# A change to a kernel

A Trainium2 kernel in raw Bass. Each change is traced through the code before it is run; then its result is given, and at the end why.

## The inputs

From the reference program:

~~~python
D_MODEL = 1024
BATCH = 1
SEQ = 512
DEPTH = 1
HEAD_DIM = 64
A_Q_HEADS = 8
A_KV_HEADS = 2
A_WINDOW = 128
B_GROUPS = ((128, 1), (512, 4), (2048, 16))
B_HEADS_PER_GROUP = 8
A_WIDTH = A_Q_HEADS * HEAD_DIM
B_WIDTH = B_HEADS_PER_GROUP * HEAD_DIM
N_BRANCHES = 2
N_BUCKETS = 32
MAX_DISTANCE = 1024
REL_HEADS = A_Q_HEADS + len(B_GROUPS) * B_HEADS_PER_GROUP
PROJ_SIZES = (A_WIDTH, A_KV_HEADS * HEAD_DIM, A_KV_HEADS * HEAD_DIM,
              len(B_GROUPS) * B_WIDTH, len(B_GROUPS) * B_WIDTH, len(B_GROUPS) * B_WIDTH,
              A_WIDTH, B_WIDTH, N_BRANCHES * D_MODEL)
IN_WIDTH = sum(PROJ_SIZES)
EPS = 1e-6
NEG_INF = -1e30
DEPTH_2 = 2
D_MIX = D_MODEL
A_HEADS = 4
A_WIDTH_2 = A_HEADS * HEAD_DIM
A_CHUNK = 128
B_HEADS = 8
B_DK = 64
B_DV = 64
B_WIDTH_2 = B_HEADS * B_DV
B_CONV = 4
B_CHUNK = 64
C_HEADS = 4
C_DK = 32
C_DV = 64
C_KEY = C_HEADS * C_DK
C_WIDTH = C_HEADS * C_DV
C_RANK = 16
C_TAU = 16.0
C_CHUNK = 64
D_FF = 2816
EPS_2 = 1e-5
def setup_inputs(seed=0):
    out = dict(first_inputs(seed))
    for name, value in second_inputs(seed + 1).items():
        if name != "x":
            out[name + "_2"] = value
    return out
def setup_inputs(seed=0):
    import zlib
    import numpy as np
    out = dict(_drawn_inputs(seed))
    spreads = {}
    factors = {'norm_gain': 8.0,
     'q_norm_a': 8.0,
     'k_norm_a': 8.0,
     'q_norm_b': 8.0,
     'k_norm_b': 8.0,
     'sink_a': 8.0,
     'b_merge': 8.0,
     'sgu_ln_g_2': 8.0,
     'sgu_ln_b_2': 58.326,
     'sgu_b_2': 3.52,
     'gdn_norm_g_2': 2.719,
     'gla_gate_up_2': 3.661,
     'gla_gate_b_2': 8.0,
     'gla_norm_g_2': 5.053}
    for name, (base, spread) in spreads.items():
        noise = np.random.default_rng([zlib.crc32(name.encode()), seed]).standard_normal(out[name].shape)
        drawn = base * np.exp(spread * noise) if base else spread * noise
        out[name] = jnp.asarray(drawn.astype(out[name].dtype))
    for name, factor in factors.items():
        out[name] = (out[name] * factor).astype(out[name].dtype)
    return out
~~~

## The kernel

This version passes the check below. Parts that the changes do not touch are left out, as marked.

~~~python
from contextlib import ExitStack
import numpy as np
import concourse.bass as bass
from concourse import mybir
F32 = mybir.dt.float32
F32R = mybir.dt.float32r
ALU = mybir.AluOpType
ACT = mybir.ActivationFunctionType
AXX = mybir.AxisListType.X
P = 128
TOK = 512
D = 1024
KT = D // P
DFF = 2816
FT = DFF // P
LAYERS = 2
ALPHA = (2.0 * LAYERS) ** 0.25
# ... lines 18 to 22 left out
UP = 2 * FT // 2
DOWN = 2 * KT
INP = 14
OUTP = KT // 2
PER = 2 * UP + 2 * DOWN + INP + OUTP
OFF_UP1, OFF_DN1 = 0, UP
OFF_IN = UP + DOWN
OFF_OUT = OFF_IN + INP
# ... lines 31 to 36 stand in the diff
ORDER = (0, 2, 1, 3)
VW = (128, 256, 256, 256)
PROJ = 22
GATE0 = PROJ
# ... lines 41 to 64 left out
def slots():
    steps = [(6, 7), (8, 9), (10, 11)] + [(12 + 3 * i, 13 + 3 * i, 14 + 3 * i) for i in range(13)]
    share, last = {}, {0: -5, 1: -5, 2: -4, 3: -3, 4: -2, 5: -1}
    for n, tiles in enumerate(steps):
# ... lines 69 to 100 left out
def const_columns():
    at, parts = {}, []
# ... lines 103 to 136 left out
PK_LN, PK_CONV, PK_GN, PK_LAN, PK_ALOG, PK_DT, PK_GB, PK_UP = 0, 48, 96, 97, 98, 99, 100, 104
# ... lines 138 to 142 left out
SIGNALS = {
    "mean_matrix_set": "1 / D is written",
    "apart_pe": "nobody waits for these three: such an increment stands between a wait and",
    "apart_dve": "an instruction that is to carry no wait of its own",
    "apart_pool": "(the same, on GpSimd)",
    "columns_set": "VectorE has set the constant columns",
    "consts_in": "constants",
    "bias_consts_in": "constants of the bias rows",
    "x_in": "the input",
    "rel_in": "relative position table",
    "first_params_in": "first block's parameters",
    "layer_params_in": "a layer's parameters",
    "spatial_params_in": "a layer's spatial gating parameters",
    "stored": "the output is in DRAM",
# ... lines 157 to 173 stand in the diff
    "conv_first": "first tap (ScalarE)",
    "conv_tap": "a further tap (VectorE)",
    "conv_silu": "silu of two tiles",
    "head_square": "squares of a tile",
    "head_ms": "each head's mean square",
    "head_std": "root",
    "head_rstd": "reciprocal",
    "head_normed": "normed tile",
    "gla_logits": "gate logits",
    "gla_pe": "TensorE: scores, keys by token, state increments, outputs",
    "gla_gate_act": "ScalarE: steps of the gates",
# ... lines 185 to 269 left out
def program(nc, stream, pk, sg, consts, bias_consts, rel, p1, x_in, out):
    with ExitStack() as ctx:
# ... lines 272 to 275 left out
        def sb(name, kb, shape, dt=F32):
            return nc.alloc_sbuf_tensor_at(name, shape, dt, offset=OFS + int(kb * K1))
# ... lines 278 to 282 left out
        xh = sb("xh", 64, [P, KT, TOK], F32R)
        xl = sb("xl", 80, [P, KT, TOK], F32R)
        hh = sb("hh", 96, [P, FT, TOK], F32R)
        hl = sb("hl", 140, [P, FT, TOK], F32R)
        silu_t = sb("sg_t", 184, [P, 2, TOK])
# ... lines 288 to 296 stand in the diff
        qT, kT, vT = qkv[:, 0:4, :], qkv[:, 4:8, :], qkv[:, 8:12, :]
        kN = sb("kN", 120, [P, PAIRS, NCH, CH])
        vN = sb("vN", 128, [P, PAIRS, NCH, CH])
# ... lines 300 to 328 left out
        oA = sb("oA", 128, [P, 2, TOK])
        stat = sb("stat", 132, [P, 4, 6])
        mv = sb("mv", 132.125, [P, 4, 2])
# ... lines 332 to 342 stand in the diff
        vg = sb("vg", 112, [P, 4, TOK])
        bias_wide = sb("btw", 120, [P, 8, 384])
        group_out = sb("og", 132, [P, 4, 4, TOK])
# ... lines 346 to 368 left out
        def C(name):
            a, w = CONST_AT[name]
            return const[:, a:a + w]
        sel = C("sel").rearrange("p (a b) -> p a b", a=PAIRS)
        seln = C("seln").rearrange("p (a b) -> p a b", a=2)
        def bc(v, n=NCH):
            return v.unsqueeze(1).to_broadcast([P, n, v.shape[1]])
        def col(v):
            return v.unsqueeze(2).to_broadcast([P, v.shape[1], CH])
        def chunks(v):
            return v.rearrange("p (c t) -> p c t", t=CH)
# ... lines 380 to 387 stand in the diff
        def n_evac(l, p, off):
            n = (min(off, OFF_DN1) + (max(off - OFF_IN, 0) if off <= OFF_DN2 else OFF_DN2 - OFF_IN)) // 2
            if p:
                n += max(min(off, OFF_IN) - OFF_DN1, 0) // 2 + max(off - OFF_DN2, 0) // 2
            return l * (E0_PER + p * 2 * KT) + BASE_E + n
        def c_no(l, off):
            return l * PER + BASE + off
        def eps_col(name):
            k = ("eps_ln", "eps2", "eps_l2").index(name)
            return cols[:, k:k + 1]
        IN_ROWS, IN_CQK, IN_CV, IN_AU, IN_AV, IN_CR, IN_Z = range(6, 13)
        def in_products_pe(l, pe, chunk_t, chunk_n, ready):
            te = nc.tensor
            for j in range(INP):
                pe.wait_ge(evac[j % 2], n_evac(l, j % 2, OFF_IN) + j // 2)
# ... lines 403 to 408 left out
                if j == IN_CQK:
                    pe.wait_ge(evac[0], n_evac(l, 0, OFF_IN) + IN_ROWS // 2 + 1)
                    te.matmul(ps[:, 4, :], params[64:80, PK_UP:PK_UP + P], rows[64:80, :], start=True, stop=True).then_inc(s["gla_logits"], 1)
# ... lines 412 to 420 left out
        def in_products_act(l, act, round_chunk):
# ... lines 422 to 424 left out
            for j in range(INP):
                p = j % 2
                n = c_no(l, OFF_IN) + j
                act.wait_ge(s["chunk_used"], n + 1)
                if j in into:
# ... lines 430 to 434 left out
                    ac.activation(dst[:, :, :], src, fn).then_inc(evac[p], 1)
                if j < 6:
                    for k in range(2):
                        t = 2 * j + k
                        ac.activation(qkv[:, t, :], ps[:, 2 * p + k, :], ACT.Copy, scale=params[:, PK_CONV + 4 * t + 3:PK_CONV + 4 * t + 4]).then_inc(s["conv_first"], 1)
# ... lines 440 to 456 left out
                if j == IN_CR:
                    act.wait_ge(s["spatial_dve"], l * 16 + 8)
                    ac.activation(sgt[:, :], mv[:, :, 1], ACT.Sqrt, bias=eps_col("eps2")).then_inc(s["spatial_std"], 1)
        def gates_act(l, act):
            ac = nc.scalar
            act.wait_ge(s["gla_logits"], l + 1)
            ac.activation(la[:, :], ps[:, 4, :], ACT.Abs, bias=params[:, PK_GB:PK_GB + 1]).then_inc(s["gla_gate_act"], 1)
            act.wait_ge(evac[0], n_evac(l, 0, OFF_IN) + IN_ROWS // 2 + 1)
# ... lines 465 to 560 left out
        def norm_squares(act, tiles, n0, first=False, t0=0):
# ... lines 562 to 565 left out
        def norm_roots(act, tiles, n0, scale, eps, first=False, t0=0):
# ... lines 567 to 577 left out
        def heads_norm_pe(pe, n_tiles, n0, first=False):
# ... lines 579 to 584 left out
        def heads_norm_dve(dve, tiles, factors, n0, then=None, first=False):
# ... lines 586 to 787 left out
        def mixer_pool(l, pool):
            gp = nc.gpsimd
# ... lines 790 to 816 left out
        def mixer_dve(l, dve):
# ... lines 818 to 891 left out
            def by_token(v):
                return v[:, :, :].rearrange("p c a -> p a c").unsqueeze(3).to_broadcast([P, PAIRS, NCH, CH])
# ... lines 894 to 912 left out
            for c in range(NCH):
# ... lines 914 to 916 left out
                ve.tensor_tensor(unew[:, :, :], u_own[:, :, c, :], ps[:, 0, 0:256].rearrange("p (a t) -> p a t", t=CH), ALU.add).then_inc(s["rec_unew"], 1)
# ... lines 918 to 924 left out
                ve.tensor_tensor(state[:, (c + 1) % 2], tmp[:, 0, 0:256].rearrange("p (a t) -> p a t", t=CH), ps[:, 3, 0:256].rearrange("p (a t) -> p a t", t=CH),
                                 ALU.add).then_inc(s["rec_state"], 1)
# ... lines 927 to 932 left out
        def own(v, r):
# ... lines 934 to 950 left out
        def rest(pool, n, p):
            pool.wait_ge(s["chunk_hi"], n + 1)
            pool.wait_ge(s["chunk_lo"], n)
            nc.gpsimd.tensor_tensor(wl[:, p, :], raw[:, p, :], wh[:, p, :].bitcast(F32), ALU.subtract).then_inc(s["chunk_lo"], 1)
        def block1_pool(pool):
            gp = nc.gpsimd
            pool.dma_start(rel_table[0:32, :], rel).then_inc(s["rel_in"], 16)
            pool.dma_start(params1[:, :], p1).then_inc(s["first_params_in"], 16)
            for k in range(KT):
                pool.wait_ge(s["h_tile_hi"], k + 1)
                gp.tensor_tensor(xl[:, k, :], h_new[:, k % 4, :], xh[:, k, :].bitcast(F32), ALU.subtract).then_inc(s["h_tile_lo"], 1)
# ... lines 962 to 976 left out
            for pr in range(PAIRS):
                pool.wait_ge(s["y_weighted"], 4 * pr + 4)
                gp.tensor_tensor(group_out[:, 1, pr, :], group_out[:, 1, pr, :], group_out[:, 2, pr, :], ALU.add).then_inc(s["y_sum"], 1)
                pool.wait_ge(s["y_sum"], 2 * pr + 1)
                gp.tensor_tensor(group_out[:, 1, pr, :], group_out[:, 1, pr, :], group_out[:, 3, pr, :], ALU.add).then_inc(s["y_sum"], 1)
                for b in range(2):
                    k = 2 * pr + b
                    pool.wait_ge(s["y_hi"], k + 1)
                    gp.tensor_tensor(yl[:, 4 * b + pr, :], group_out[:, b, pr, :], yh[:, 4 * b + pr, :].bitcast(F32), ALU.subtract).then_inc(s["y_lo"], 1)
            for f in range(4):
                pool.wait_ge(s["merge_hi"], f + 1)
# ... lines 988 to 994 stand in the diff
            def first_chunk(p):
                act.wait_ge(landed[p], 16)
                ac.activation(wh[:, p, :], raw[:, p, :], ACT.Copy).then_inc(s["chunk_hi"], 1)
            act.wait_ge(s["x_in"], 16)
            for k in range(KT):
                if k >= 4:
                    act.wait_ge(s["ms_x"], k - 3)
                ac.activation(bsq[:, X_SLOT[k % 4], :], x[:, k, :], ACT.Square).then_inc(s["sq_x"], 1)
# ... lines 1003 to 1005 left out
            ac.activation(bsq[:, 2, :], ps[:, 5, :], ACT.Sqrt, bias=eps_col("eps_l2")).then_inc(s["rms_x"], 1)
            first_chunk(1)
            for k in range(KT):
                act.wait_ge(s["h_tile"], k + 1)
                ac.activation(xh[:, k, :], h_new[:, k % 4, :], ACT.Copy).then_inc(s["h_tile_hi"], 1)
            def copy_out(j):
                c, t = divmod(j, 2)
                kind, a = tile_kind(j)
                act.wait_ge(s["chunk_used"] if t else s["tile_done"], c + 1)
                src = ps[:, j % 2, :]
                if kind == "v":
                    w, col = VW[ORDER[a // 4]], v_col(a)
                    ac.activation(vg[:, 2 * t:2 * t + 2, col:col + w], src[:, 0:2 * w].rearrange("p (a b) -> p a b", a=2), ACT.Copy).then_inc(s["tile_copied"], 1)
                elif kind == "z":
                    if a == 6:
                        act.wait_ge(s["qk_normed"], len(QK))
                    ac.activation(gate_tile(a), src, ACT.Copy).then_inc(s["tile_copied"], 1)
                else:
# ... lines 1024 to 1026 left out
                    if kind == "q":
                        ac.activation(back(bsq[:, m % 2, :]), tiled(src, r), ACT.Square).then_inc(s["qk_square"], 1)
                        ac.activation(back(qg[:, q_slot(a), :]), tiled(src, r), ACT.Copy).then_inc(s["tile_copied"], 1)
                    else:
                        ac.activation(own(bsq[:, m % 2, :], r), view(src, r), ACT.Square).then_inc(s["qk_square"], 1)
                        ac.activation(own(kg[:, k_slot(a), :], r), view(src, r), ACT.Copy).then_inc(s["tile_copied"], 1)
            def roots(i):
                for m in (2 * i, 2 * i + 1):
# ... lines 1035 to 1037 left out
                    ac.activation(bsq[:, 2 + m % 2, :], ps[:, 2 + m % 2, :], ACT.Sqrt, bias=eps_col("eps_l2")).then_inc(s["qk_std"], 1)
# ... lines 1039 to 1060 left out
            for g in range(4):
                act.wait_ge(s["stat_ps"], g + 1)
                ac.activation(tiled(stat_rows[0:8, g, :], VIEW[g]), back(ps[0:8, 2 + g, :]), ACT.Copy).then_inc(s["stat_max"], 1)
# ... lines 1064 to 1070 left out
            ac.activation(shared[0:8, 0, :], shared[0:8, 0, :], ACT.Exp, bias=params1[0:8, P1_SINK:P1_SINK + 1]).then_inc(s["stat_exp"], 1)
# ... lines 1072 to 1106 left out
        def block1_dve(dve, rest_chunk):
# ... lines 1108 to 1128 left out
            def normed(m):
                kind, a = tile_kind(QK[m])
                first = a < 4
# ... lines 1132 to 1237 left out
        def block1_pe(pe):
# ... lines 1239 to 1253 left out
            def features(n, kk, rh, rl, dst, w0, width, block):
                p = n % 2
                steps = [(w, r, k) for k in range(kk) for w, r in ((wh, rh), (wh, rl), (wl, rh))]
# ... lines 1257 to 1267 left out
                            mm.then_inc(s["chunk_used"] if t else s["tile_done"], 1)
# ... lines 1269 to 1291 left out
                                        mm.then_inc(s["chunk_used"] if t else s["tile_done"], 1)
# ... lines 1293 to 1299 left out
                                    mm.then_inc(s["chunk_used"] if t else s["tile_done"], 1)
# ... lines 1301 to 1371 left out
            def h_tile(n, t):
                mm = features(n, KT, lambda k: xh[:, k, :], lambda k: xl[:, k, :], ps[:, 2 * (n % 2) + t, :], t * P, P, 256)
                if t:
                    mm.then_inc(s["chunk_used"], 1)
# ... lines 1376 to 1395 left out
            for f in range(4):
# ... lines 1397 to 1411 left out
                mm.then_inc(s["chunk_used"], 1)
                n += 3
            for j in range(4):
# ... lines 1415 to 1426 left out
                mm.then_inc(s["chunk_used"], 1)
                n += 1
        @block.sync
        def _(sp):
            sp.dma_start(x[:, :, :], x_in).then_inc(s["x_in"], 16)
            sp.dma_start(raw[:, 0, :], stream[0]).then_inc(landed[0], 16)
            sp.dma_start(const[:, :], consts).then_inc(s["consts_in"], 16)
            sp.dma_start(raw[:, 1, :], stream[1]).then_inc(landed[1], 16)
            sp.dma_start(bias_cst[:, :], bias_consts).then_inc(s["bias_consts_in"], 16)
            with sp.Fori(1, N_CHUNKS // 2) as i:
                for p in range(2):
# ... lines 1438 to 1446 stand in the diff
            gp = nc.gpsimd
            def hidden_rest(l, w, i):
                n = l * 22 + w * 11 + i + 1
# ... lines 1450 to 1482 stand in the diff
            ac = nc.scalar
            def round_chunk(n, p):
                act.wait_ge(landed[p], (n - p) * 8 + 16)
                act.wait_ge(s["chunk_used"], n - 1)
                ac.activation(wh[:, p, :], raw[:, p, :], ACT.Copy).then_inc(s["chunk_hi"], 1)
            def up(l, w, i, off):
                n = c_no(l, off) + i * 2
                act.wait_ge(s["chunk_used"], n + 1)
                act.wait_ge(evac[1], n_evac(l, 1, off) + i)
                ac.activation(silu_t[:, :, :], ps[:, 0:2, :], ACT.Silu).then_inc(evac[0], 1)
                round_chunk(n + 2, 0)
# ... lines 1494 to 1537 stand in the diff
            def rest_chunk(n, p):
                dve.wait_ge(s["chunk_hi"], n + 1)
                ve.tensor_tensor(wl[:, p, :], raw[:, p, :], wh[:, p, :].bitcast(F32), ALU.subtract).then_inc(s["chunk_lo"], 1)
            def up(l, w, i, off):
                n = c_no(l, off) + i * 2
                rest_chunk(n + 2, 0)
                dve.wait_ge(s["chunk_used"], n + 2)
                dve.wait_ge(evac[0], n_evac(l, 0, off) + i + 1)
# ... lines 1546 to 1579 stand in the diff
            dve.memset(cols[:, 2:3], EPS_L2).then_inc(s["columns_set"], 1)
            dve.memset(exp_a[:, :], 0.0).then_inc(s["columns_set"], 1)
            dve.wait_ge(s["columns_set"], 4)
            dve.sem_inc(s["level_t"], 8)
            block1_dve(dve, rest_chunk)
            with dve.Fori(0, LAYERS) as l:
                dve.wait_ge(s["chunk_lo"], c_no(l, OFF_UP1) + 2)
                dve.sem_inc(s["apart_dve"], 1)
                with dve.Fori(0, UP // 2) as i:
# ... lines 1589 to 1610 stand in the diff
                with dve.Fori(0, UP // 2) as i:
# ... lines 1612 to 1619 stand in the diff
            te = nc.tensor
            def accumulate(dst, ks, wslice, rh, rl, start, stop):
                steps = []
                for k in ks:
                    steps += [(wh, rh, k), (wh, rl, k), (wl, rh, k)]
                for m, (w, r, k) in enumerate(steps):
                    mm = te.matmul(dst, wslice(w, k), r(k), start=(start and m == 0), stop=(stop and m == len(steps) - 1))
                return mm
            def chunk_t(l, off, i, p, cols=256, order=range(KT), ready=None):
                n = c_no(l, off) + i
                pe.wait_ge(s["chunk_lo"], n + 1)
                if ready:
# ... lines 1632 to 1637 left out
                    mm.then_inc(s["chunk_used"], 1)
# ... lines 1639 to 1643 left out
                mm.then_inc(s["chunk_used"], 1)
            def chunk_n(l, off, i, p):
                n = c_no(l, off) + i
                pe.wait_ge(s["chunk_lo"], n + 1)
                for t in range(4):
                    steps = [(xx, w, k) for k in range(KT) for xx, w in ((xh, wh), (xl, wh), (xh, wl))]
                    dst = ps[:, 2 * p + t // 2, 256 * (t % 2):256 * (t % 2) + 256]
                    for m, (a, w, k) in enumerate(steps):
                        mm = te.matmul(dst, a[:, k, t * P:(t + 1) * P], w[:, p, k * 256:(k + 1) * 256],
                                       start=(m == 0), stop=(m == len(steps) - 1))
                mm.then_inc(s["chunk_used"], 1)
            def up(l, w, i, off, ready=None):
                for p in range(2):
# ... lines 1657 to 1680 stand in the diff
            with pe.Fori(0, LAYERS) as l:
                up(l, 0, 0, OFF_UP1, normed(l, 0))
                with pe.Fori(1, UP // 2) as i:
                    up(l, 0, i, OFF_UP1)
# ... lines 1685 to 1700 stand in the diff
                    up(l, 1, i, OFF_UP2)
# ... lines 1702 to 1709 stand in the diff
    return w.reshape(k // P, P, n // cols, cols).transpose(2, 1, 0, 3).reshape(n // cols, P, k // P * cols)
def pad(c):
    out = np.zeros(c.shape[:2] + (2048,), c.dtype)
    out[:, :, :c.shape[2]] = c
# ... lines 1714 to 1719 left out
def layer_chunks(a, l):
# ... lines 1721 to 1725 left out
    order = [blocks(w[:, c:c + 256], 256) for c in (512, 768, 1024, 1280, 1536, 1792)]
# ... lines 1727 to 1775 left out
def lay_out(a):
    parts = first_chunks(a)
# ... lines 1778 to 1802 left out
~~~

## The check

Each version is built for the chip and then run in the instruction-level simulator with its race detector on. The run must end, and the outputs must be finite and agree with the reference within bounds. A version can fail by a data race, a semaphore race, a deadlock, NaN or inf, wrong values, a read of memory that it has not written, or a refusal by the build. The simulator fills memory that was never written with NaN and refuses most reads of bytes that still belong to an earlier tile.

## Change 1, to the kernel above

~~~diff
--- before.py
+++ after.py
@@ -31,6 +31,8 @@
 OFF_UP2 = OFF_OUT + OUTP
 OFF_DN2 = OFF_UP2 + UP
 K1 = 1024
+EARLY, LATE = (0, 1, 2, 3, 4, 6), (5, 7)
+X_ORDER = (0, 1, 2, 3, 5, 4, 7, 6)
 VIEW = (1, 1, 4, 4)
 HALF = (128, 64, 64, 64)
 WIDE = (True, True, False, False)
@@ -157,17 +159,26 @@
     "chunk_hi": "ScalarE has rounded a chunk to its hi part",
     "chunk_lo": "a chunk's lo part is written",
     "chunk_used": "TensorE is through with a chunk",
-    "x_parts_even": "an even tile of x and its parts are written",
-    "x_parts_odd": "an odd tile's",
+    "x_parts_early": "a tile of x's parts, of those VectorE subtracts",
+    "x_parts_late": "and of those GpSimd subtracts",
     "hidden_hi": "two hidden tiles' hi parts",
     "hidden_lo": "and their lo parts",
     "z_sum": "the running sum of z over tiles",
-    "ln_mean": "mean",
-    "ln_centred": "a centred tile",
-    "ln_square": "its square",
-    "ln_var": "added to the variance",
-    "ln_std": "root",
-    "ln_rstd": "reciprocal",
+    "ln_shift": "the mean of the first four tiles",
+    "ln_shifted": "a tile less that mean",
+    "ln_square": "a shifted tile's square",
+    "ln_square_sum": "added to the sum of squares",
+    "out_early": "the last but one tile of the mixer's product is in PSUM",
+    "out_early_x": "and added to x",
+    "ln_mean": "mean of the shifted tiles, over all partitions",
+    "ln_mean_sb": "and in SBUF",
+    "ln_columns": "mean and mean square by token",
+    "ln_column": "VectorE's steps on these columns",
+    "ln_std": "root by token",
+    "ln_diagonal": "1 / std on the diagonal",
+    "ln_rstd": "1 / std over all partitions",
+    "ln_centred": "a tile centred by VectorE",
+    "ln_centred_pool": "and by GpSimd",
     "ln_scaled": "a tile times gain / std",
     "ln_x": "ScalarE has written a tile of x",
     "ln_hi": "its hi part",
@@ -288,9 +299,10 @@
         hidden = sb("hf", 188, [P, 2, TOK])
         zacc = sb("zacc", 184, [P, TOK])
         zn = sb("zn", 96, [P, KT, TOK])
-        sq = sb("sq", 112, [P, 4, TOK])
-        rstd = sb("rstd", 192, [P, TOK])
-        std = sb("std", 194, [P, TOK])
+        sqacc = sb("sqa", 186, [P, TOK])
+        sqt = sb("sqt", 188, [P, 2, TOK])
+        diag = sb("diag", 192, [P, 4, P])
+        lncol = sb("lncol", 194, [P, 4, 4])
         const = sb("cst", 196, [P, NC])
         params = sb("pkt", 196 + NC * 4 / K1 + 0.03125, [P, NPK])
         qkv = sb("qkv", 96, [P, 12, TOK])
@@ -332,11 +344,13 @@
         sgt = sb("sgt", 132.25, [P, 4])
         gtA = sb("gtA", 132.5, [P, NCH])
         cols = sb("cols", 206.25, [P, 8])
+        exp_root = cols[:, 7:8]
         ps = nc.alloc_psum_tensor("ps", [P, 8, TOK], F32)
         Xb = qkv[:, 8:12, :].rearrange("p a (c t) -> p a c t", t=CH)
         oT = qkv[:, 8:12, :]
         bk = qkv[:, 4:8, :].rearrange("p a (c t) -> p a c t", t=CH)
         nwT, u_own = Tm, LT
+        shift_ps, mean_ps, col_ps, rstd_ps = (ps[:, b, :] for b in (4, 5, 6, 7))
         sgw = sgp[:, SG_W:SG_W + 512].rearrange("p (h i) -> p h i", i=P)
         qg = sb("qg", 96, [P, 4, TOK])
         kg = sb("kg", 104, [P, 4, TOK])
@@ -380,8 +394,13 @@
         landed = [sem("landed0"), sem("landed1")]
         evac = [sem("evac0"), sem("evac1")]
         s = {name: sem(name) for name in SIGNALS}
-        xr = [s["x_parts_even"], s["x_parts_odd"]]
+        xr = [s["x_parts_early"], s["x_parts_late"]]
         block = ctx.enter_context(nc.Block())
+        def parts(k):
+            return xr[k in LATE]
+        def parts_at(l, w, k):
+            own = LATE if k in LATE else EARLY
+            return (l * 3 + w) * len(own) + own.index(k) + 1
         BASE_E = (BASE - MERGE0) // 2
         E0_PER = (OFF_DN1 + OFF_DN2 - OFF_IN) // 2
         N_CHUNKS = BASE + LAYERS * PER + 2
@@ -988,7 +1007,7 @@
                 gp.tensor_tensor(merge_l[:, 2 * f:2 * f + 2, :], merge[:, 2, :, :], merge_h[:, 2 * f:2 * f + 2, :].bitcast(F32), ALU.subtract).then_inc(s["merge_lo"], 1)
             for k in range(KT):
                 pool.wait_ge(s["x1_hi"], k + 1)
-                gp.tensor_tensor(xl[:, k, :], x[:, k, :], xh[:, k, :].bitcast(F32), ALU.subtract).then_inc(xr[k % 2], 1)
+                gp.tensor_tensor(xl[:, k, :], x[:, k, :], xh[:, k, :].bitcast(F32), ALU.subtract).then_inc(parts(k), 1)
         X_SLOT = (0, 1, 3, 5)
         def block1_act(act, round_chunk):
             ac = nc.scalar
@@ -1438,9 +1457,9 @@
                     sp.wait_ge(s["chunk_lo"], i * 2 + p - 1)
                     sp.dma_start(raw[:, p, :], stream[bass.ds(i * 2 + p, 1)].rearrange("a p n -> (a p) n")).then_inc(landed[p], 16)
             for m in range(4):
-                k = 4 * (m % 2) + m // 2
-                sp.wait_ge(s["ln_x"], 24 * LAYERS - KT + 2 * m + 2)
-                sp.dma_start(out[:, k:k + 3:2, :], x[:, k:k + 3:2, :]).then_inc(s["stored"], 16)
+                k = 2 * m
+                sp.wait_ge(s["ln_x"], 24 * LAYERS - KT + max(X_ORDER.index(k), X_ORDER.index(k + 1)) + 1)
+                sp.dma_start(out[:, k:k + 2, :], x[:, k:k + 2, :]).then_inc(s["stored"], 16)
             sp.wait_ge(s["stored"], 4 * 16)
         @block.gpsimd
         def _(pool):
@@ -1450,33 +1469,39 @@
                 pool.wait_ge(s["hidden_hi"], n)
                 gp.tensor_tensor(hl[:, bass.ds(i * 2, 2), :], hidden[:, :, :], hh[:, bass.ds(i * 2, 2), :].bitcast(F32), ALU.subtract).then_inc(s["hidden_lo"], 1)
             def down_rests(l, off):
-                with pool.Fori(0, KT) as f:
+                with pool.Fori(0, KT - 1) as f:
                     for p in range(2):
                         rest(pool, c_no(l, off) + f * 2 + p + 2, p)
-            def norm_rest(l, w):
-                for k in range(0, KT, 2):
-                    pool.wait_ge(s["ln_hi"], l * 24 + w * 8 + k + 1)
-                    pool.wait_ge(s["ln_x"], l * 24 + w * 8 + k // 2 + 1)
-                    gp.tensor_tensor(xl[:, k, :], x[:, k, :], xh[:, k, :].bitcast(F32), ALU.subtract).then_inc(xr[0], 1)
+                rest(pool, c_no(l, off) + DOWN, 0)
+            def norm_pool(l, w, last):
+                n = l * 3 + w
+                pool.wait_ge(s["ln_mean_sb"], n + 1)
+                for k in range(2, 6):
+                    gp.tensor_tensor(x[:, k, :], x[:, k, :], sqt[:, 0, :], ALU.subtract).then_inc(s["ln_centred_pool"], 1)
+                rest(pool, last, 1)
+                for k in LATE:
+                    pool.wait_ge(s["ln_hi"], n * 8 + k + 1)
+                    pool.wait_ge(s["ln_x"], n * 8 + X_ORDER.index(k) + 1)
+                    gp.tensor_tensor(xl[:, k, :], x[:, k, :], xh[:, k, :].bitcast(F32), ALU.subtract).then_inc(parts(k), 1)
             block1_pool(pool)
             pool.sem_inc(s["hidden_lo"], 1)
             with pool.Fori(0, LAYERS) as l:
-                for r in range(2):
-                    pool.wait_ge(xr[r], l * 12 + 4)
+                for k in (EARLY[-1], LATE[-1]):
+                    pool.wait_ge(parts(k), parts_at(l, 0, k))
                 pool.dma_start(params[:, :], pk[bass.ds(l, 1)].rearrange("a p n -> (a p) n")).then_inc(s["layer_params_in"], 16)
                 with pool.Fori(0, UP // 2) as i:
                     hidden_rest(l, 0, i)
                 down_rests(l, OFF_DN1)
-                norm_rest(l, 0)
+                norm_pool(l, 0, c_no(l, OFF_DN1) + DOWN + 1)
                 pool.dma_start(sgp[:, :], sg[bass.ds(l, 1)].rearrange("a p n -> (a p) n")).then_inc(s["spatial_params_in"], 16)
                 mixer_pool(l, pool)
-                for j in range(OUTP):
+                for j in range(OUTP - 1):
                     rest(pool, c_no(l, OFF_OUT) + j + 2, j % 2)
-                norm_rest(l, 1)
+                norm_pool(l, 1, c_no(l, OFF_OUT) + OUTP + 1)
                 with pool.Fori(0, UP // 2) as i:
                     hidden_rest(l, 1, i)
                 down_rests(l, OFF_DN2)
-                norm_rest(l, 2)
+                norm_pool(l, 2, c_no(l, OFF_DN2) + DOWN + 1)
                 pool.wait_ge(s["ln_x"], l * 24 + 24)
         @block.scalar
         def _(act):
@@ -1494,44 +1519,92 @@
                 act.wait_ge(evac[1], n_evac(l, 1, off) + i + 1)
                 ac.activation(hh[:, bass.ds(i * 2, 2), :], hidden[:, :, :], ACT.Copy).then_inc(s["hidden_hi"], 1)
                 round_chunk(n + 3, 1)
-            def norm(l, w):
-                for k in range(KT):
-                    act.wait_ge(s["ln_centred"], l * 24 + w * 8 + k + 1)
+            def squares(l, w, tiles, evicted=None):
+                for k in tiles:
+                    n = (l * 3 + w) * 6
+                    act.wait_ge(s["ln_shifted"], (l * 3 + w) * 8 + k + 1)
                     if k >= 4:
-                        act.wait_ge(s["ln_var"], l * 24 + w * 8 + k - 3)
-                    ac.activation(sq[:, k % 4, :], x[:, k, :], ACT.Square).then_inc(s["ln_square"], 1)
-                act.wait_ge(s["ln_var"], l * 24 + w * 8 + 8)
-                ac.activation(std[:, :], ps[:, 5, :], ACT.Sqrt, bias=eps_col("eps_ln")).then_inc(s["ln_std"], 1)
+                        evicted(k)
+                    if k >= 3:
+                        act.wait_ge(s["ln_square_sum"], n + k - 2)
+                    ac.activation(sqt[:, k % 2, :] if k else sqacc[:, :], x[:, k, :], ACT.Square).then_inc(s["ln_square"], 1)
+            def root_table(l):
+                ac.activation(exp_root[:, :], cols[:, 0:1], ACT.Sqrt)
+            def norm(l, w, last):
+                n = l * 3 + w
+                act.wait_ge(s["ln_mean"], n + 1)
+                ac.activation(sqt[:, 0, :], mean_ps, ACT.Copy).then_inc(s["ln_mean_sb"], 1)
+                act.wait_ge(s["ln_column"], n * 4 + 3)
+                ac.activation(lncol[:, 2, :], lncol[:, 1, :], ACT.Sqrt, bias=eps_col("eps_ln")).then_inc(s["ln_std"], 1)
+                round_chunk(last, 1)
                 c = PK_LN + 16 * w + 8
-                for k in range(KT):
-                    act.wait_ge(s["ln_scaled"], l * 24 + w * 8 + k + 1)
+                def part(k):
+                    act.wait_ge(s["ln_scaled"], n * 8 + k + 1)
                     ac.activation(xh[:, k, :], zn[:, k, :], ACT.Identity, bias=params[:, c + k:c + k + 1]).then_inc(s["ln_hi"], 1)
-                    if k % 2 == 0:
-                        ac.activation(x[:, k, :], zn[:, k, :], ACT.Identity, bias=params[:, c + k:c + k + 1]).then_inc(s["ln_x"], 1)
-                for k in range(1, KT, 2):
+                def whole(k):
                     ac.activation(x[:, k, :], zn[:, k, :], ACT.Identity, bias=params[:, c + k:c + k + 1]).then_inc(s["ln_x"], 1)
-                act.wait_ge(s["ln_x"], l * 24 + w * 8 + 8)
+                part(0)
+                part(1)
+                whole(0)
+                part(2)
+                whole(1)
+                part(3)
+                whole(2)
+                part(4)
+                whole(3)
+                part(5)
+                whole(5)
+                part(6)
+                whole(4)
+                part(7)
+                whole(7)
+                whole(6)
+                act.wait_ge(s["ln_x"], n * 8 + 8)
+            def down(l, w, off):
+                def evicted(k):
+                    act.wait_ge(evac[1], n_evac(l, 1, off) + k + 1)
+                with act.Fori(0, 5) as f:
+                    for p in range(2):
+                        round_chunk(c_no(l, off) + f * 2 + p + 2, p)
+                n = c_no(l, off) + 2
+                squares(l, w, (0, 1, 2, 3))
+                for f in (5, 6):
+                    squares(l, w, (f - 1,), evicted)
+                    round_chunk(n + 2 * f, 0)
+                    round_chunk(n + 2 * f + 1, 1)
+                squares(l, w, (6,), evicted)
+                round_chunk(n + 14, 0)
+                root_table(l)
+                squares(l, w, (7,), evicted)
+                norm(l, w, n + 15)
             act.wait_ge(s["consts_in"], 16)
             block1_act(act, round_chunk)
             with act.Fori(0, LAYERS) as l:
                 act.wait_ge(s["layer_params_in"], l * 16 + 16)
                 with act.Fori(0, UP // 2) as i:
                     up(l, 0, i, OFF_UP1)
-                with act.Fori(0, KT) as f:
-                    for p in range(2):
-                        round_chunk(c_no(l, OFF_DN1) + f * 2 + p + 2, p)
-                norm(l, 0)
+                down(l, 0, OFF_DN1)
                 in_products_act(l, act, round_chunk)
                 mixer_act(l, act)
-                for j in range(OUTP):
-                    round_chunk(c_no(l, OFF_OUT) + j + 2, j % 2)
-                norm(l, 1)
+                def evicted(k):
+                    if k < 6:
+                        act.wait_ge(evac[0], n_evac(l, 0, OFF_OUT) + 2)
+                    elif k == 6:
+                        act.wait_ge(s["out_early_x"], l + 1)
+                    else:
+                        act.wait_ge(evac[1], n_evac(l, 1, OFF_OUT) + 2)
+                n = c_no(l, OFF_OUT) + 2
+                round_chunk(n, 0)
+                round_chunk(n + 1, 1)
+                squares(l, 1, (0, 1, 2, 3))
+                round_chunk(n + 2, 0)
+                squares(l, 1, (4, 5, 6), evicted)
+                root_table(l)
+                squares(l, 1, (7,), evicted)
+                norm(l, 1, n + 3)
                 with act.Fori(0, UP // 2) as i:
                     up(l, 1, i, OFF_UP2)
-                with act.Fori(0, KT) as f:
-                    for p in range(2):
-                        round_chunk(c_no(l, OFF_DN2) + f * 2 + p + 2, p)
-                norm(l, 2)
+                down(l, 2, OFF_DN2)
         @block.vector
         def _(dve):
             ve = nc.vector
@@ -1546,34 +1619,90 @@
                 dve.wait_ge(s["hidden_lo"], l * 22 + w * 11 + i + 1)
                 ve.tensor_tensor(hidden[:, :, :], ps[:, 2:4, :], silu_t[:, :, :], ALU.mult).then_inc(evac[1], 1)
                 rest_chunk(n + 3, 1)
-            def down(l, w, i, off):
-                for q in range(2):
-                    f = i * 2 + q
-                    n = c_no(l, off) + i * 4 + q * 2
-                    dve.wait_ge(s["chunk_used"], n + 2)
-                    xf = x[:, bass.ds(f, 1), :].rearrange("p a t -> p (a t)")
-                    ve.scalar_tensor_tensor(out=xf, in0=ps[:, 2 * q, :], scalar=0.5 / ALPHA, in1=xf, op0=ALU.mult, op1=ALU.add).then_inc(evac[1], 1)
-                    dve.wait_ge(evac[1], n_evac(l, 1, off) + f + 1)
-                    dve.wait_ge(s["z_sum"], l * 27 + w * 9 + f + 1)
-                    ve.tensor_tensor(zacc[:, :], zacc[:, :], xf, ALU.add).then_inc(s["z_sum"], 1)
+            def add_sum(l, w, k, m):
+                dve.wait_ge(s["z_sum"], l * 27 + w * 9 + m)
+                ve.tensor_tensor(zacc[:, :], zacc[:, :], x[:, k, :], ALU.add).then_inc(s["z_sum"], 1)
+            def shift(l, w):
+                n = l * 3 + w
+                dve.wait_ge(s["ln_shift"], n + 1)
+                for k in range(KT):
+                    ve.scalar_tensor_tensor(out=x[:, k, :], in0=shift_ps, scalar=-2.0, in1=x[:, k, :], op0=ALU.mult, op1=ALU.add).then_inc(s["ln_shifted"], 1)
+                dve.wait_ge(s["z_sum"], l * 27 + w * 9 + 5)
+                ve.scalar_tensor_tensor(out=zacc[:, :], in0=shift_ps, scalar=-8.0, in1=zacc[:, :], op0=ALU.mult, op1=ALU.add).then_inc(s["z_sum"], 1)
+            def add_squares(l, w, tiles):
+                n = l * 3 + w
+                for k in tiles:
+                    dve.wait_ge(s["ln_square"], n * 8 + k + 1)
+                    if k > 1:
+                        dve.wait_ge(s["ln_square_sum"], n * 6 + k - 1)
+                    ve.tensor_tensor(sqacc[:, :], sqacc[:, :], sqt[:, k % 2, :], ALU.add).then_inc(s["ln_square_sum"], 1)
+            def down(l, w, off):
+                with dve.Fori(0, 2) as i:
+                    for q in range(2):
+                        f = i * 2 + q
+                        dve.wait_ge(s["chunk_used"], c_no(l, off) + i * 4 + q * 2 + 2)
+                        xf = x[:, bass.ds(f, 1), :].rearrange("p a t -> p (a t)")
+                        ve.scalar_tensor_tensor(out=xf, in0=ps[:, 2 * q, :], scalar=0.5 / ALPHA, in1=xf, op0=ALU.mult, op1=ALU.add).then_inc(evac[1], 1)
+                        dve.wait_ge(evac[1], n_evac(l, 1, off) + f + 1)
+                        dve.wait_ge(s["z_sum"], l * 27 + w * 9 + f + 1)
+                        ve.tensor_tensor(zacc[:, :], zacc[:, :], xf, ALU.add).then_inc(s["z_sum"], 1)
+                shift(l, w)
+                for f in range(4, KT):
+                    dve.wait_ge(s["chunk_used"], c_no(l, off) + f * 2 + 2)
+                    dve.wait_ge(s["ln_shifted"], (l * 3 + w) * 8 + f + 1)
+                    ve.scalar_tensor_tensor(out=x[:, f, :], in0=ps[:, f % 2 * 2, :], scalar=0.5 / ALPHA, in1=x[:, f, :], op0=ALU.mult, op1=ALU.add).then_inc(evac[1], 1)
+                    if f < 7:
+                        dve.wait_ge(evac[1], n_evac(l, 1, off) + f + 1)
+                        add_sum(l, w, f, f + 2)
+                        add_squares(l, w, ((1, 2, 3, 4), (5,), (6,))[f - 4])
+                dve.wait_ge(evac[1], n_evac(l, 1, off) + KT)
             def norm(l, w):
-                dve.wait_ge(s["ln_mean"], l * 3 + w + 1)
-                for k in range(KT):
-                    ve.tensor_tensor(x[:, k, :], x[:, k, :], ps[:, 4, :], ALU.subtract).then_inc(s["ln_centred"], 1)
-                dve.wait_ge(s["ln_std"], l * 3 + w + 1)
-                ve.reciprocal(rstd[:, :], std[:, :]).then_inc(s["ln_rstd"], 1)
-                dve.wait_ge(s["ln_rstd"], l * 3 + w + 1)
-                for k in range(KT + 3):
-                    if k < KT:
-                        c = PK_LN + 16 * w + k
-                        ve.scalar_tensor_tensor(out=zn[:, k, :], in0=x[:, k, :], scalar=params[:, c:c + 1], in1=rstd[:, :], op0=ALU.mult, op1=ALU.mult).then_inc(s["ln_scaled"], 1)
-                    j = k - 2
-                    if j > 0 and j % 2:
-                        dve.wait_ge(s["ln_hi"], l * 24 + w * 8 + j + 1)
-                        dve.wait_ge(s["ln_scaled"], l * 24 + w * 8 + j + 1)
-                        c = PK_LN + 16 * w + 8 + j
-                        ve.scalar_tensor_tensor(out=xl[:, j, :], in0=zn[:, j, :], scalar=params[:, c:c + 1], in1=xh[:, j, :].bitcast(F32),
-                                                op0=ALU.add, op1=ALU.subtract).then_inc(xr[1], 1)
+                n = l * 3 + w
+                def centre(k):
+                    ve.tensor_tensor(x[:, k, :], x[:, k, :], sqt[:, 0, :], ALU.subtract).then_inc(s["ln_centred"], 1)
+                dve.wait_ge(s["ln_mean_sb"], n + 1)
+                centre(0)
+                dve.wait_ge(s["ln_columns"], n + 1)
+                ve.tensor_copy(lncol[:, 0, :], col_ps[:, 0:4]).then_inc(s["ln_column"], 1)
+                dve.wait_ge(s["ln_column"], n * 4 + 1)
+                ve.tensor_tensor(lncol[:, 1, :], lncol[:, 0, :], lncol[:, 0, :], ALU.mult).then_inc(s["ln_column"], 1)
+                dve.wait_ge(s["ln_column"], n * 4 + 2)
+                ve.tensor_tensor(lncol[:, 1, :], col_ps[:, 4:8], lncol[:, 1, :], ALU.subtract).then_inc(s["ln_column"], 1)
+                dve.wait_ge(s["ln_std"], n + 1)
+                ve.reciprocal(lncol[:, 3, :], lncol[:, 2, :]).then_inc(s["ln_column"], 1)
+                dve.wait_ge(s["ln_column"], n * 4 + 4)
+                ve.scalar_tensor_tensor(out=diag[:, :, :], in0=C("ident").unsqueeze(1).to_broadcast([P, 4, P]), scalar=float(D),
+                                        in1=lncol[:, 3, :].unsqueeze(2).to_broadcast([P, 4, P]), op0=ALU.mult, op1=ALU.mult).then_inc(s["ln_diagonal"], 1)
+                for k in (1, 6, 7):
+                    centre(k)
+                def scaled(k):
+                    if 2 <= k < 6:
+                        dve.wait_ge(s["ln_centred_pool"], n * 4 + k - 1)
+                    else:
+                        dve.wait_ge(s["ln_centred"], n * 4 + (0, 1, 6, 7).index(k) + 1)
+                    c = PK_LN + 16 * w + k
+                    ve.scalar_tensor_tensor(out=zn[:, k, :], in0=x[:, k, :], scalar=params[:, c:c + 1], in1=rstd_ps, op0=ALU.mult, op1=ALU.mult).then_inc(s["ln_scaled"], 1)
+                def low(k):
+                    dve.wait_ge(s["ln_hi"], n * 8 + k + 1)
+                    dve.wait_ge(s["ln_scaled"], n * 8 + k + 1)
+                    c = PK_LN + 16 * w + 8 + k
+                    ve.scalar_tensor_tensor(out=xl[:, k, :], in0=zn[:, k, :], scalar=params[:, c:c + 1], in1=xh[:, k, :].bitcast(F32),
+                                            op0=ALU.add, op1=ALU.subtract).then_inc(parts(k), 1)
+                dve.wait_ge(s["ln_rstd"], n + 1)
+                scaled(0)
+                scaled(1)
+                low(0)
+                scaled(2)
+                low(1)
+                scaled(3)
+                low(2)
+                scaled(4)
+                low(3)
+                scaled(5)
+                low(4)
+                scaled(6)
+                scaled(7)
+                low(6)
             dve.memset(mean_matrix[:, :], 1.0 / D).then_inc(s["mean_matrix_set"], 1)
             dve.memset(cols[:, 0:1], EPS2 / ALPHA ** 2).then_inc(s["columns_set"], 1)
             dve.memset(cols[:, 1:2], EPS2).then_inc(s["columns_set"], 1)
@@ -1589,22 +1718,36 @@
                     up(l, 0, i, OFF_UP1)
                 dve.wait_ge(evac[1], n_evac(l, 1, OFF_DN1))
                 ve.memset(zacc[:, :], 0.0).then_inc(s["z_sum"], 1)
-                with dve.Fori(0, KT // 2) as i:
-                    down(l, 0, i, OFF_DN1)
+                down(l, 0, OFF_DN1)
                 norm(l, 0)
                 in_products_dve(l, dve, rest_chunk)
                 mixer_dve(l, dve)
                 dve.wait_ge(s["delta_done"], l * 4 + 4)
                 ve.memset(zacc[:, :], 0.0).then_inc(s["z_sum"], 1)
-                for j in range(OUTP):
-                    n = c_no(l, OFF_OUT) + j
+                def add_products(j):
                     p = j % 2
-                    dve.wait_ge(s["chunk_used"], n + 1)
+                    dve.wait_ge(s["chunk_used"], c_no(l, OFF_OUT) + j + 1)
+                    if j == 2:
+                        dve.wait_ge(s["ln_shifted"], l * 24 + 8 + 6)
                     ve.scalar_tensor_tensor(out=x[:, 2 * j:2 * j + 2, :], in0=ps[:, 2 * p:2 * p + 2, :], scalar=1.0 / ALPHA, in1=x[:, 2 * j:2 * j + 2, :], op0=ALU.mult, op1=ALU.add).then_inc(evac[p], 1)
                     dve.wait_ge(evac[p], n_evac(l, p, OFF_OUT) + j // 2 + 1)
                     for k in range(2):
-                        dve.wait_ge(s["z_sum"], l * 27 + 9 + 2 * j + k + 1)
-                        ve.tensor_tensor(zacc[:, :], zacc[:, :], x[:, 2 * j + k, :], ALU.add).then_inc(s["z_sum"], 1)
+                        add_sum(l, 1, 2 * j + k, 2 * j + k + (1 if j < 2 else 2))
+                add_products(0)
+                add_products(1)
+                shift(l, 1)
+                add_products(2)
+                add_squares(l, 1, (1, 2, 3))
+                for k, ready in ((6, (s["out_early"], l + 1)), (7, (s["chunk_used"], c_no(l, OFF_OUT) + OUTP))):
+                    dve.wait_ge(*ready)
+                    dve.wait_ge(s["ln_shifted"], l * 24 + 8 + k + 1)
+                    ve.scalar_tensor_tensor(out=x[:, k, :], in0=ps[:, k - 4, :], scalar=1.0 / ALPHA, in1=x[:, k, :], op0=ALU.mult, op1=ALU.add).then_inc(
+                        evac[1] if k == 7 else s["out_early_x"], 1)
+                    if k == 6:
+                        dve.wait_ge(s["out_early_x"], l + 1)
+                        add_sum(l, 1, 6, 8)
+                        add_squares(l, 1, (4, 5, 6))
+                dve.wait_ge(evac[1], n_evac(l, 1, OFF_OUT) + 2)
                 norm(l, 1)
                 dve.wait_ge(s["chunk_lo"], c_no(l, OFF_UP2) + 2)
                 dve.sem_inc(s["apart_dve"], 1)
@@ -1612,8 +1755,7 @@
                     up(l, 1, i, OFF_UP2)
                 dve.wait_ge(evac[1], n_evac(l, 1, OFF_DN2))
                 ve.memset(zacc[:, :], 0.0).then_inc(s["z_sum"], 1)
-                with dve.Fori(0, KT // 2) as i:
-                    down(l, 2, i, OFF_DN2)
+                down(l, 2, OFF_DN2)
                 norm(l, 2)
         @block.tensor
         def _(pe):
@@ -1657,24 +1799,51 @@
                     pe.wait_ge(evac[p], n_evac(l, p, off) + i)
                     chunk_t(l, off, i * 2 + p, p, ready=None if p else ready)
             def normed(l, w):
-                return lambda k: pe.wait_ge(xr[k % 2], l * 12 + w * 4 + k // 2 + 1)
-            def down(l, w, i, off):
-                for q in range(2):
-                    pe.wait_ge(evac[1], n_evac(l, 1, off) + i * 2 + q - 1)
-                    for p in range(2):
-                        n = c_no(l, off) + i * 4 + q * 2 + p
-                        pe.wait_ge(s["chunk_lo"], n + 1)
-                        if p and q == 0:
-                            pe.wait_ge(s["hidden_lo"], l * 22 + w * 11 + 12)
-                        mm = accumulate(ps[:, 2 * q, :], range(11), lambda w_, k: w_[:, p, k * P:(k + 1) * P],
-                                        lambda k: hh[:, 11 * p + k, :], lambda k: hl[:, 11 * p + k, :], p == 0, p == 1)
-                        mm.then_inc(s["chunk_used"], 1)
+                return lambda k: pe.wait_ge(parts(k), parts_at(l, w, k))
+            def down_half(l, w, f, q, p, off):
+                n = c_no(l, off) + f * 2 + p
+                pe.wait_ge(s["chunk_lo"], n + 1)
+                mm = accumulate(ps[:, 2 * q, :], range(11), lambda w_, k: w_[:, p, k * P:(k + 1) * P],
+                                lambda k: hh[:, 11 * p + k, :], lambda k: hl[:, 11 * p + k, :], p == 0, p == 1)
+                mm.then_inc(s["chunk_used"], 1)
+            def down(l, w, off):
+                with pe.Fori(0, 2) as i:
+                    for q in range(2):
+                        pe.wait_ge(evac[1], n_evac(l, 1, off) + i * 2 + q - 1)
+                        down_half(l, w, i * 2 + q, q, 0, off)
+                        if q == 0:
+                            pe.wait_ge(s["hidden_lo"], l * 22 + w // 2 * 11 + 12)
+                        down_half(l, w, i * 2 + q, q, 1, off)
+                for f in range(4, KT):
+                    pe.wait_ge(evac[1], n_evac(l, 1, off) + f - 1)
+                    down_half(l, w, f, f % 2, 0, off)
+                    if f == 4:
+                        shift(l, w)
+                    if f == 7:
+                        sums(l, w)
+                    down_half(l, w, f, f % 2, 1, off)
+                pe.wait_ge(evac[1], n_evac(l, 1, off) + KT)
+            def shift(l, w):
+                pe.wait_ge(s["z_sum"], l * 27 + w * 9 + 5)
+                te.matmul(shift_ps, C("feat_mean"), zacc[:, :], start=True, stop=True).then_inc(s["ln_shift"], 1)
+            def by_token(m, v, first, last):
+                for t in range(4):
+                    mm = te.matmul(col_ps[:, 4 * m + t:4 * m + t + 1], v[:, t * P:(t + 1) * P], C("feat_mean")[:, 0:1], start=first and m == 0 and t == 0, stop=last and m == 1 and t == 3)
+                return mm
+            def sums(l, w):
+                pe.wait_ge(s["z_sum"], l * 27 + w * 9 + 9)
+                te.matmul(mean_ps, C("feat_mean"), zacc[:, :], start=True, stop=False)
+                by_token(0, zacc, True, False)
+                pe.wait_ge(s["ln_square_sum"], (l * 3 + w) * 6 + 6)
+                by_token(1, sqacc, False, False)
             def norm(l, w):
-                pe.wait_ge(s["z_sum"], l * 27 + w * 9 + 9)
-                te.matmul(ps[:, 4, :], C("feat_mean"), zacc[:, :], start=True, stop=True).then_inc(s["ln_mean"], 1)
-                for k in range(KT):
-                    pe.wait_ge(s["ln_square"], l * 24 + w * 8 + k + 1)
-                    te.matmul(ps[:, 5, :], C("feat_mean"), sq[:, k % 4, :], start=(k == 0), stop=(k == KT - 1)).then_inc(s["ln_var"], 1)
+                n = l * 3 + w
+                te.matmul(mean_ps, C("feat_mean"), x[:, 7, :], start=False, stop=True).then_inc(s["ln_mean"], 1)
+                by_token(0, x[:, 7, :], False, False)
+                pe.wait_ge(s["ln_square"], n * 8 + 8)
+                by_token(1, sqt[:, 1, :], False, True).then_inc(s["ln_columns"], 1)
+                pe.wait_ge(s["ln_diagonal"], n + 1)
+                te.matmul(rstd_ps, C("feat_mean"), diag[:, :, :].rearrange("p a t -> p (a t)"), start=True, stop=True).then_inc(s["ln_rstd"], 1)
             pe.sem_inc(s["level_x"], 4)
             pe.sem_inc(s["level_tx"], 4)
             block1_pe(pe)
@@ -1685,16 +1854,32 @@
                 pe.wait_ge(s["hidden_lo"], l * 22 + 7)
                 pe.wait_ge(evac[0], n_evac(l, 0, OFF_DN1))
                 pe.sem_inc(s["apart_pe"], 1)
-                with pe.Fori(0, KT // 2) as i:
-                    down(l, 0, i, OFF_DN1)
+                down(l, 0, OFF_DN1)
                 norm(l, 0)
                 in_products_pe(l, pe, chunk_t, chunk_n, normed(l, 1))
                 mixer_pe(l, pe)
-                for j in range(OUTP):
+                order = (0, 1, 6, 7, 2, 3, 4, 5)
+                for j in range(2):
                     pe.wait_ge(evac[j % 2], n_evac(l, j % 2, OFF_OUT) + j // 2)
-                    order = (0, 1, 6, 7, 2, 3, 4, 5)
                     chunk_t(l, OFF_OUT, j, j % 2, order=order,
                             ready=None if j else lambda k: pe.wait_ge(s["mixed_lo"], l * 8 + order.index(k) + 1))
+                def out_tile(j, t, ks):
+                    p = j % 2
+                    return accumulate(ps[:, 2 * p + t, :], ks, lambda w, k: w[:, p, k * 256 + t * P:k * 256 + (t + 1) * P],
+                                      lambda k: xh[:, k, :], lambda k: xl[:, k, :], ks[0] == 0, ks[-1] == KT - 1)
+                for j in (2, 3):
+                    pe.wait_ge(evac[j % 2], n_evac(l, j % 2, OFF_OUT) + j // 2)
+                    pe.wait_ge(s["chunk_lo"], c_no(l, OFF_OUT) + j + 1)
+                    mm = out_tile(j, 0, range(KT))
+                    if j == 2:
+                        shift(l, 1)
+                        out_tile(j, 1, range(KT)).then_inc(s["chunk_used"], 1)
+                    else:
+                        mm.then_inc(s["out_early"], 1)
+                        out_tile(j, 1, range(5))
+                        sums(l, 1)
+                        out_tile(j, 1, range(5, KT)).then_inc(s["chunk_used"], 1)
+                pe.wait_ge(evac[1], n_evac(l, 1, OFF_OUT) + 2)
                 norm(l, 1)
                 up(l, 1, 0, OFF_UP2, normed(l, 2))
                 with pe.Fori(1, UP // 2) as i:
@@ -1702,8 +1887,7 @@
                 pe.wait_ge(s["hidden_lo"], l * 22 + 11 + 7)
                 pe.wait_ge(evac[0], n_evac(l, 0, OFF_DN2))
                 pe.sem_inc(s["apart_pe"], 1)
-                with pe.Fori(0, KT // 2) as i:
-                    down(l, 1, i, OFF_DN2)
+                down(l, 2, OFF_DN2)
                 norm(l, 2)
 def blocks(w, cols):
     k, n = w.shape
~~~

### Trace

1. The hunks, in order.
   - Constants: `EARLY`, `LATE`, `X_ORDER`.
   - Signals: `x_parts_early/late` and the new `ln_*` and `out_early*` names.
   - SBUF: `sqacc` 186-188, `sqt` 188-192, `diag` 192-194, `lncol` 194 plus 64 bytes. `sq`, `rstd` and `std` go.
   - `exp_root` is `cols` column 7. PSUM names are `shift_ps`, `mean_ps`, `col_ps`, `rstd_ps`, banks 4 to 7.
   - `parts` and `parts_at` count tiles. Block 1 on GpSimd uses `parts(k)`.
   - Sync: output DMAs of adjacent tile pairs, waiting on `ln_x`.
   - GpSimd: the last `rest` moves into `norm_pool`, which also centres tiles 2 to 5.
   - ScalarE: squares are taken during the product; `down` and `root_table` are new and `norm` is rewritten.
   - VectorE: `shift`, `add_squares`, a split `down`, token-column statistics, a new output projection.
   - TensorE: `shift`, `by_token`, `sums`, a split `down`, `out_tile`.

2. Parts counters. Block 1 adds 6 early (0,1,2,3,4,6) and 2 late (5,7). For l=0, w=0, `parts_at` gives 6 for tile 6 and 2 for tile 7. Each norm adds `low(0..4)`, `low(6)`: 6 early; GpSimd adds 2 late. For l=1, w=0, tile 6 gives 3*6+6=24, which is block 1 plus three norms. Increments follow `EARLY.index`. Closed.

3. Chunk counts in a down product, c = `c_no(l, off)`. GpSimd: seven loop trips cover c+2 to c+15, then `rest(..., c+16, 0)`, and c+17 in `norm_pool`. ScalarE: five trips cover c+2 to c+11, then c+12 to c+15, c+16, and `norm(l, w, n + 15)` = c+17. Slots match parity. For the output, ScalarE rounds c+2, c+3, c+4, c+5; GpSimd does three and c+5. Closed.

4. Can VectorE's first `rest_chunk` after a norm pass GpSimd's last increment of `chunk_lo`? After norm 0 the next lo parts are GpSimd's own, in `mixer_pool`; VectorE has no `rest_chunk` before the second `up`, which follows norm 1. After norms 1 and 2 VectorE waits for `chunk_lo`, `c_no(...)+2`. Ordered.

5. `z_sum`, nine per norm. Memset 1; tiles 0 to 3 reach 5; `shift` waits 5 and gives 6; tiles 4, 5, 6 wait 6, 7, 8 and give 9. `sums` waits 9. In the output projection `2*j+k+1` gives 1 to 4, then for j=2 6 and 7, and `add_sum(l, 1, 6, 8)`. The same nine.

6. Does down deadlock? TensorE f=4, second half, follows `shift`, which needs `z_sum` 5, after f=3. ScalarE's loop ends at c+11, needing chunk c+9 used, which is f=4's second half. Then squares 0 to 3 need `ln_shifted`. VectorE's f=4 evacuates, then adds squares 1 to 4; ScalarE's square 4 waits for evac 5 and sum 2. Both come first. Rounding c+12 and c+13 needs chunks 10 and 11, already rounded. Square 5 needs evac 6, issued before VectorE asks for square 5.

7. The last trip: before f=7's second half TensorE runs `sums`, needing sum 6, hence square 6. ScalarE reaches square 6 after c+15, which needs chunk 13 used (f=6). Square 6 needs evac 7, from f=6. No cycle: c+16 needs only chunk 14, f=7's first half.

8. Output projection. TensorE j=2 runs `shift` between tiles, needing `add_products(1)`. j=3 signals `out_early`, writes bank 3 for five k, then waits for sum 6. VectorE adds squares 1 to 3, takes tile 6 from bank 2 while TensorE is in bank 3, and adds squares 4 to 6. ScalarE's square 6 waits for `out_early_x`, issued before VectorE's wait for it. `evac[0]` gets j=0 and 2, `evac[1]` gets j=1 and tile 7: two each, as `n_evac` counts. No cycle.

9. Square slots. k=2,4,6 use `sqt` 0 and k=1,3,5,7 use 1. The write of k waits for `n + k - 2`, the sum of k-2. The mean overwrites slot 0 only after `ln_mean`, which follows TensorE's wait for sum 6. `sqt` lies on `hidden`: its last GpSimd reader is covered by TensorE's `hidden_lo` wait (12, or 23 for w=2), then `chunk_used`, VectorE and `ln_shifted`. `sqacc` lies on the second half of `silu_t`, read by VectorE before it shifts. Closed for down. The mixer's buffers in 184-196 are left out.

10. PSUM bits. `by_token` has start only on column 0 of its first call. The Trainium skill's PSUM page states that this clears the bank's bits, and that a later matmul without it overwrites where clear and adds where set. Columns 1 to 7 are first overwritten, then tile 7 is added. All eight columns are read after `ln_columns`. `mean_ps` is another bank, so its open group survives; the product banks 0 to 3 are separate too. The last `stop` is on the matmul of column 7; the same page says that flag has no effect on hardware.

11. Arithmetic. `shift_ps` is the four-tile sum over 1024, so the four-tile mean is twice it. x loses 2 of it, and `zacc`, over four tiles, loses 8. Tiles 4 to 7 are shifted before their product is added. A constant per token drops out under centring. Variance is mean square less squared mean. `diag` carries D/std and `feat_mean` 1/D, giving 1/std on all partitions; block t, column p is token 128t+p, as in `by_token`. Shifting limits cancellation.

12. Operands. `scaled`, `shift` and the column subtraction each read one PSUM tensor. GpSimd reads the SBUF mean. Matmul inputs are SBUF, outputs at most 512 columns. Column counter: copy 1, square 2, difference 3, reciprocal 4, each waited for.

13. Does centring overwrite x too soon? `centre(7)` follows `ln_columns`, after TensorE's reads of tile 7 and ScalarE's square 7. GpSimd's tiles 2 to 5 follow `ln_mean_sb`, which ScalarE issues after all squares and TensorE after `z_sum` 9. `scaled(2..5)` wait for pool counts 1 to 4; the others for 1 to 4 in order 0,1,6,7. Closed.

14. x writes. `whole` runs 0,1,2,3,5,4,7,6, equal to `X_ORDER`, each after its `part`. GpSimd tile 5 waits for 5, tile 7 for 7. Output pairs wait for 2, 4, 6, 8. `zn` lies under `qkv` and `hh`; the next writers follow products that needed all parts, or VectorE's later work. The parameter DMA follows `ln_x` l*24+24 and the early and late waits.

15. `root_table` writes `cols` column 7 with no increment and nothing printed reads it. Its input column 0 is set in the prologue. Whether `exp_a` shares that column is left out. It is only written by ScalarE among printed lines.

16. Nothing was found. The riskiest access is the mean written into `sqt` slot 0 and read by two engines, closed by TensorE's wait for `ln_square_sum` + 6 before `ln_mean`. Unseen mixer aliases at 184-196 and the shared accumulation bank remain as smaller risks. The forecast is a pass.

Verdict before the run: it passes the check (chance of passing: 82 in 100).

### Result

The version passed the check. It also gave the right result on a Trainium2 chip.

## Why change 1 passed

A near version failed with a data race:

~~~text
PsumBankConflict: PSUM bank conflict (core 0): Activation READ(ps) and the earlier DVE READ(ps) both use PSUM bank 5, partitions 0-31, and nothing orders them: the earlier instruction is DVE instruction #632 and engine Activation is only synchronized with DVE instructions through #631.
Prior Instruction I-4170 : DVE TensorTensor wait:S[ln_mean]>=R[DVE_tmp_4063] out=[dt.float32@x_52_set:[[4096, 128], [1, 512]]] in=[dt.float32@x_52_set:[[4096, 128], [1, 512]], dt.float32@ps_set+2560:[[4096, 128], [1, 512]]] op=AluOpType.subtract  update:S[ln_centred]++1
[cut]
~~~

From that version to this one:

~~~diff
--- before.py
+++ after.py
@@ -1660,6 +1660,6 @@
                 n = l * 3 + w
                 def centre(k):
-                    ve.tensor_tensor(x[:, k, :], x[:, k, :], mean_ps, ALU.subtract).then_inc(s["ln_centred"], 1)
-                dve.wait_ge(s["ln_mean"], n + 1)
+                    ve.tensor_tensor(x[:, k, :], x[:, k, :], sqt[:, 0, :], ALU.subtract).then_inc(s["ln_centred"], 1)
+                dve.wait_ge(s["ln_mean_sb"], n + 1)
                 centre(0)
                 dve.wait_ge(s["ln_columns"], n + 1)
~~~

Bank 5 is the easiest place to break. `mean_ps` is bank 5 and is wanted by three engines. ScalarE copies it to SBUF (`ac.activation(sqt[:, 0, :], mean_ps, ACT.Copy)`), because GpSimd cannot read PSUM and centres tiles 2 to 5.

In the near version VectorE also read `mean_ps`, after `dve.wait_ge(s["ln_mean"], n + 1)`. ScalarE's copy waits for the same signal, so nothing ordered the two reads. The message shows the VectorE subtract waiting on `ln_mean`, reading `ps_set+2560` (5 times 512) and incrementing `ln_centred`. The message does not print the Activation READ, but it can only be that copy: ScalarE's next step waits for `ln_column`, which VectorE raises after `centre(0)`, so a later ScalarE read would be ordered after it.

The rule is in the message and the Trainium skill's PSUM page: two engines may not access one bank and quadrant at once, two reads included.

Here `centre` reads `sqt[:, 0, :]` after `dve.wait_ge(s["ln_mean_sb"], n + 1)`. In the norm ScalarE is then the only reader of bank 5, and VectorE and GpSimd share an SBUF copy. Slot 0 is free for it because TensorE waits for `(l * 3 + w) * 6 + 6` of `ln_square_sum` before `ln_mean`. Under their new names `shift_ps`, `col_ps` and `rstd_ps`, banks 4, 6 and 7 are read by VectorE alone in the printed lines; ScalarE does read bank 4 elsewhere, in `gates_act`.

The trace in hindsight. The forecast was right. Steps 6 to 8, on deadlock, and 9, 10 and 13, on reuse and order, carry it; their counts hold when recounted. 

There is a gap. No step asks which engines read bank 5 at once. Step 12 lists VectorE's PSUM inputs and step 13 notes `ln_mean_sb` for GpSimd, but the move of `centre` to SBUF is not tied to a bank conflict. Step 16 ranks the reuse of `sqt` slot 0 as riskiest, which is real but not what the near version met.

Steps 9 and 15 left open the mixer's buffers at 184-196 and the place of `exp_a`; the passing run settles both for the simulator, and the chip run gave the right result.

To carry over. When a change copies a PSUM result to SBUF for one engine, list every engine that reads that bank after the same signal: two reads of one bank and quadrant by ScalarE and VectorE conflict unless a wait orders them or one reads the SBUF copy.
